# A change to a kernel

A Trainium2 kernel in Tile. Each change is traced through the code before it is run; then its result is given, and at the end why.

## The inputs

From the reference program:

~~~python
D_MODEL = 2048
BATCH = 1
SEQ = 256
DEPTH = 1
D_MIX = D_MODEL
D_FOX = D_MIX // 2
D_HGRN = D_MIX - D_FOX
FOX_HEADS = 8
FOX_HEAD_DIM = D_FOX // FOX_HEADS
HGRN_EXPAND = 128
HGRN_HEADS = D_HGRN // HGRN_EXPAND
HGRN_DV = D_HGRN // HGRN_HEADS
D_FF = 5632
CONV_WIDTH = 3
PLE_DIM = 256
Q_BLOCK = 128
CHUNK = 64
EPS = 1e-6
OFF_FOX_K = D_FOX
OFF_FOX_V = 2 * D_FOX
OFF_FOX_F = 3 * D_FOX
OFF_HG_Q = OFF_FOX_F + FOX_HEADS
OFF_HG_F = OFF_HG_Q + D_HGRN
OFF_HG_I = OFF_HG_F + D_HGRN
OFF_HG_G = OFF_HG_I + D_HGRN
N_IN = OFF_HG_G + D_HGRN
N_MIXERS = 2
GRID_W = 64
NA_HEADS = 16
NA_HEAD_DIM = D_MODEL // NA_HEADS
WIN_H = 8
WIN_W = 16
ML_PROJ_FACTOR = 2
ML_INNER = ML_PROJ_FACTOR * D_MODEL
ML_HEADS = 4
ML_HEAD_DIM = ML_INNER // ML_HEADS
ML_QKV_BLOCK = 4
ML_CONV_K = 4
ML_CHUNK = 64
MLP_HIDDEN = 4 * D_MODEL
RMS_EPS = 1e-6
LN_EPS = 1e-5
_drawn_inputs = setup_inputs
def setup_inputs(seed=0):
    out = dict(first_inputs(seed))
    for name, value in second_inputs(seed + 1).items():
        if name != "x":
            out[name + "_2"] = value
    return out
def setup_inputs(seed=0):
    import zlib
    import numpy as np
    out = dict(_drawn_inputs(seed))
    spreads = {}
    factors = {'g_mix_pre': 3.326,
     'g_hgrn_out': 8.0,
     'g_mix_post': 7.411,
     'g_ffn_pre': 7.154,
     'conv_b': 7.525,
     'g_ffn_post': 8.0,
     'g_ple_in': 8.0,
     'g_ple_post': 8.0,
     'norm_mix_2': 8.0,
     'norm_mlp_2': 13.58,
     'na_q_gain_2': 8.0,
     'na_k_gain_2': 8.0,
     'na_rel_bias_2': 5.902}
    for name, (base, spread) in spreads.items():
        noise = np.random.default_rng([zlib.crc32(name.encode()), seed]).standard_normal(out[name].shape)
        drawn = base * np.exp(spread * noise) if base else spread * noise
        out[name] = __import__('jax').numpy.asarray(drawn.astype(out[name].dtype))
    for name, factor in factors.items():
        out[name] = (out[name] * factor).astype(out[name].dtype)
    return out
~~~

## The kernel

This version passes the check below. Parts that the changes do not touch are left out, as marked.

~~~python
import math
from contextlib import ExitStack
import concourse.bass as bass
import concourse.tile as tile
from concourse import mybir
from concourse._compat import with_exitstack
F32 = mybir.dt.float32
F32R = mybir.dt.float32r
U8 = mybir.dt.uint8
AF = mybir.ActivationFunctionType
ALU = mybir.AluOpType
AX = mybir.AxisListType.X
P = 128
T = 256
D = 2048
KD = D // P
DF = 5632
HID = 8192
N_IN = 7176
# ... lines 20 to 25 stand in the diff
C_QG = C_CB + 88
C_KG = C_QG + 1
C_BF = C_KG + 1
# ... lines 29 to 35 stand in the diff
    nc = tc.nc
    PSUM = bass.MemoryType.PSUM
    cp = ctx.enter_context(tc.tile_pool(name="cp", bufs=1))
    sp = ctx.enter_context(tc.tile_pool(name="sp", bufs=4))
# ... lines 40 to 74 stand in the diff
            t = xp.tile([P, 4, 512], F32R, name="xt")
            out_.append(t)
        return out_
    def xk(tiles, k):
        return tiles[k // 4][:, k % 4, :]
    def put(dst, a, n, src):
# ... lines 81 to 187 stand in the diff
            fg = s1.tile([P, H * T], F32, name="fg")
            q = s1.tile([P, H * T], F32, name="q")
            kk = s1.tile([P, H * T], F32, name="kk")
            cu = s1.tile([P, H * T], F32, name="cu")
# ... lines 192 to 199 stand in the diff
            nc.scalar.activation(t1, t1, AF.Ln, bias=1.0)
            nc.vector.scalar_tensor_tensor(kk, fg, 0.0, t1, ALU.max, ALU.add)
# ... lines 202 to 213 stand in the diff
                    ps = aux.tile([P, 512], F32, name="ps")
                    for j in range(2):
                        o = (2 * hp + j) * T
                        for b in range(2):
                            sl = slice(o + b * P, o + (b + 1) * P)
                            nc.tensor.matmul(ps[:, j * T + b * P:j * T + (b + 1) * P], lhs[:, sl], rhs[:, sl], start=True, stop=True)
                    m = lv[:, li * P:(li + 1) * P]
                    for b, so in ((0, 0), (1, 256)):
                        nc.vector.copy_predicated(S[:, 2 * hp:2 * hp + 2, so:so + P], m.unsqueeze(1).to_broadcast([P, 2, P]),
                                                  ps.rearrange("p (j b t) -> p j b t", j=2, b=2)[:, :, b, :])
            end = blk(cu)[:, :, 63:64]
            E = s1.tile([P, H * T], F32, name="E", bufs=2)
            nc.vector.tensor_sub(blk(E), end.to_broadcast([P, 4 * H, 64]), blk(cu))
# ... lines 227 to 229 left out
            E2 = s1.tile([P, H * T], F32, name="E", bufs=2)
# ... lines 231 to 237 left out
            ps = aux.tile([P, 512], F32, name="ps")
# ... lines 239 to 241 left out
            for li in range(1, 7):
# ... lines 243 to 246 left out
                if b > 1:
                    E = s1.tile([P, H * T], F32, name="E", bufs=2)
# ... lines 249 to 254 left out
                else:
                    E = s1.tile([P, H * T], F32, name="E", bufs=2)
                    nc.scalar.activation(seg(E)[:, :, 1, :], seg(gl)[:, :, 1, :], AF.Exp)
                    nc.scalar.copy(seg(QK)[:, :, 0, :], seg(kk)[:, :, 0, :])
                    nc.vector.tensor_mul(seg(QK)[:, :, 1, :], seg(q)[:, :, 1, :], seg(E)[:, :, 1, :])
                products(QK, QK, li)
            products(kk, q, 7)
            for tt in range(2):
                po = aux.tile([P, 512], F32, name="ps")
                for h in range(H):
                    o, hs = po[:, h * P:(h + 1) * P], slice(h * P, (h + 1) * P)
                    if tt == 0:
                        nc.tensor.matmul(o, S[:, h, 0:P], iv[:, 0, hs], start=True, stop=True)
                    else:
                        nc.tensor.matmul(o, S[:, h, P:2 * P], iv[:, 0, hs], start=True, stop=False)
# ... lines 270 to 276 stand in the diff
                nc.vector.tensor_mul(y3(y), y3(po), r[:, :H].unsqueeze(2).to_broadcast([P, H, P]))
                nc.vector.tensor_mul(y3(y), y3(y), vc[:, C_GH:C_GH + P].unsqueeze(1).to_broadcast([P, H, P]))
                nc.vector.tensor_mul(y, y, sg[:, tt, :])
                pt = aux.tile([P, 512], F32, name="ps")
                for h in range(H):
                    nc.tensor.transpose(pt[:, h * P:(h + 1) * P], y[:, h * P:(h + 1) * P], ident)
                hi = AT[2 + g][:, :, tt * P:(tt + 1) * P]
                nc.scalar.copy(hi, y3(pt))
                nc.vector.tensor_sub(AT[2 + g][:, :, T + tt * P:T + (tt + 1) * P], y3(pt), hi.bitcast(F32))
        vf = s1.tile([P, 2, 1032], F32, name="vf")
        ls = s1.tile([P, 2, 8], F32, name="ls")
        cq = s1.tile([P, 2, 8], F32, name="cq")
# ... lines 289 to 295 stand in the diff
            nc.scalar.activation(t, f, AF.Abs)
            nc.scalar.activation(t, t, AF.Exp, scale=-1.0)
            nc.scalar.activation(t, t, AF.Ln, bias=1.0)
            nc.vector.scalar_tensor_tensor(ls, f, 0.0, t, ALU.min, ALU.subtract)
            ps = aux.tile([P, 512], F32, name="ps")
            nc.tensor.matmul(ps[:, :8], tri, ls[:, 0, :], start=True, stop=True)
            nc.tensor.matmul(ps[:, 8:16], ones, ls[:, 0, :], start=True, stop=False)
            nc.tensor.matmul(ps[:, 8:16], tri, ls[:, 1, :], start=False, stop=True)
            nc.vector.tensor_copy(cq.rearrange("p h n -> p (h n)"), ps[:, :16])
            ps = aux.tile([P, 512], F32, name="ps")
            nc.tensor.matmul(ps[:8, :P], ls[:, 0, :], tri, start=True, stop=True)
            nc.tensor.matmul(ps[:8, P:T], ls[:, 0, :], ones, start=True, stop=False)
            nc.tensor.matmul(ps[:8, P:T], ls[:, 1, :], tri, start=False, stop=True)
            nc.vector.tensor_scalar_mul(cT, ps[:8, :T], -1.0)
# ... lines 310 to 317 stand in the diff
                t = s1.tile([P, 384], F32, name="pr", bufs=2)
                mx = sp.tile([P, 2], F32, name="mx")
                sm = sp.tile([P, 2], F32, name="sm")
                ps = aux.tile([P, 512], F32, name="ps")
                for qt, n, a in ((0, P, 0), (1, T, P)):
                    o = ps[:, a:a + n]
# ... lines 324 to 326 left out
                    nc.vector.scalar_tensor_tensor(s, o, cq[:, qt, hd:hd + 1], cs[:, K_MSK + T - n:K_MSK + T], ALU.add, ALU.add)
                    nc.vector.reduce_max(mx[:, qt:qt + 1], s, axis=AX, negate=True)
                    nc.scalar.activation(s, s, AF.Exp, bias=mx[:, qt:qt + 1], accum_out=sm[:, qt:qt + 1])
# ... lines 330 to 332 left out
                pt = aux.tile([P, 512], F32, name="ps")
                for b in range(3):
                    nc.tensor.transpose(pt[:, b * P:(b + 1) * P], t[:, b * P:(b + 1) * P], ident)
                pT = s1.tile([P, 384], F32, name="pT", bufs=2)
                nc.scalar.copy(pT, pt[:, :384])
                po = aux.tile([P, 512], F32, name="ps")
                hs = slice(hd * P, (hd + 1) * P)
                nc.tensor.matmul(po[:, :P], vf[:, 0, hs], pT[:, :P], start=True, stop=True)
                nc.tensor.matmul(po[:, P:T], vf[:, 0, hs], pT[:, P:T], start=True, stop=False)
                nc.tensor.matmul(po[:, P:T], vf[:, 1, hs], pT[:, T:], start=False, stop=True)
                put(xk(AT, hd), 0, T, po[:, :T])
        hgrn(0)
        hgrn(1)
        fox_vf()
        for hp in range(4):
# ... lines 348 to 477 stand in the diff
                tk = s3.tile([P, 2, 512], F32, name="tk", bufs=1)
                def evac(h, ps, tk=tk):
                    sh = sp.tile([P, 8], F32, name="ss")
                    for a in range(4):
                        j = s3.tile([P, P], F32, name="junk")
                        nc.scalar.activation(j, ps[:, a * P:(a + 1) * P], AF.Square, scale=rs[h][:, :1], accum_out=sh[:, a:a + 1])
                    r = rstd_of(sh[:, :4], 4, 1.0 / P)
# ... lines 485 to 491 stand in the diff
                        for h in range(2):
                            hd = 2 * ap_ + a
                            nc.tensor.transpose(pt[:, a * T + h * P:a * T + (h + 1) * P], tk[:, h, hd * P:(hd + 1) * P], ident)
                    nc.scalar.mul(hT[:, 2 * ap_:2 * ap_ + 2, :].rearrange("p a t -> p (a t)"), pt, vc[:, gcol:gcol + 1])
                qk.append(hT)
            for a in range(4):
                hd = 4 * ch + a
                bt = s3.tile([P, 512], F32, name="bt")
                nc.sync.dma_start(bt, na_bias[hd])
                ps = aux.tile([P, 512], F32, name="ps")
# ... lines 502 to 508 left out
                for qt in range(2):
                    nc.scalar.activation(t[:, qt, :], t[:, qt, :], AF.Exp, bias=mx[:, qt:qt + 1], accum_out=sm[:, qt:qt + 1])
# ... lines 511 to 513 left out
                pt = aux.tile([P, 512], F32, name="ps")
                for kt in range(2):
                    for qt in range(2):
                        nc.tensor.transpose(pt[:, kt * T + qt * P:kt * T + (qt + 1) * P], t[:, qt, kt * P:(kt + 1) * P], ident)
                pT = s3.tile([P, 512], F32, name="pT")
                nc.scalar.copy(pT, pt)
                po = aux.tile([P, 512], F32, name="ps")
                for kt in range(2):
# ... lines 522 to 570 stand in the diff
    i = np.arange(P)
    c[:, K_ID:K_ID + P] = np.eye(P)
# ... lines 573 to 579 stand in the diff
        m[:, n] = (s == t) if b == 0 else (s // (2 * b) == t // (2 * b)) & (s % (2 * b) < b) & (t % (2 * b) >= b)
    return c, m.reshape(P, -1)
def _arrays(inputs):
    import numpy as np
    g = {k: np.asarray(v) for k, v in inputs.items()}
    col = lambda a: a.reshape(-1, P).T
    vec = np.zeros((P, N_VEC), np.float32)
    for c, n in ((C_GIN, "g_mix_pre"), (C_GFFN, "g_ffn_pre"), (C_GPLE, "g_ple_in"), (C_GNA, "norm_mix_2"), (C_GMLP, "norm_mlp_2")):
        vec[:, c:c + KD] = col(g[n][0])
    for j in range(3):
        vec[:, C_CW + j * 88:C_CW + (j + 1) * 88] = col(g["conv_w"][0, j])
    vec[:, C_CB:C_CB + 88] = col(g["conv_b"][0])
    vec[:, C_QG] = g["na_q_gain_2"][0]
    vec[:, C_KG] = g["na_k_gain_2"][0]
    vec[:, C_BF:C_BF + 8] = g["b_fox_f"][0][None, :]
    vec[:, C_GH:C_GH + P] = g["g_hgrn_out"][0][None, :]
    rel = g["na_rel_bias_2"][0]
    t = np.arange(T)
    r, c = t // 64, t % 64
    start = np.clip(c - 8, 0, 48)
    dr = r[None, :] - r[:, None] + 7
    dc = c[None, :] - c[:, None]
    inside = (c[None, :] >= start[:, None]) & (c[None, :] < start[:, None] + 16)
# ... lines 603 to 615 stand in the diff
    from concourse.bass_utils import run_bass_kernel_spmd
    nc = bacc.Bacc("TRN2", target_bir_lowering=False, num_devices=1)
    arrays, args = {}, []
    for name, a in _arrays(inputs).items():
        a = np.ascontiguousarray(a)
        arrays[f"in_{name}"] = a
        args.append(nc.dram_tensor(f"in_{name}", a.shape, mybir.dt.from_np(a.dtype), kind="ExternalInput").ap())
    args.append(nc.dram_tensor("out_h", (T, D), F32, kind="ExternalOutput").ap())
# ... lines 624 to 626 left out
    return r.results[0]["out_h"].reshape(1, T, D)
~~~

## The check

Each version is built for the chip and then run in the instruction-level simulator with its race detector on. The run must end, and the outputs must be finite and agree with the reference within bounds. A version can fail by a data race, a semaphore race, a deadlock, NaN or inf, wrong values, a read of memory that it has not written, or a refusal by the build. The simulator fills memory that was never written with NaN and refuses most reads of bytes that still belong to an earlier tile. Tile gives a tile its slot at its first write; tiles of one tag take their slots in the order in which the code first writes them, while other ready work may be reordered; a deadlock over slots is found when the kernel is built.

## Change 1, to the kernel above

~~~diff
--- before.py
+++ after.py
@@ -20,6 +20,7 @@
 EPS = 1e-6
 NEG = -1e30
 LEVELS = (64, 32, 16, 8, 4, 2, 1, 0)
+H4 = 4 * T
 C_GIN, C_GFFN, C_GPLE, C_GNA, C_GMLP = 0, 16, 32, 48, 64
 C_CW = 80
 C_CB = C_CW + 3 * 88
@@ -29,7 +30,38 @@
 C_GH = C_BF + 8
 N_VEC = C_GH + 128
 K_ID, K_TRI, K_ONE, K_MSK, K_RST = 0, 128, 256, 384, 640
-N_CST = K_RST + 512
+N_CST = K_RST + T
+FFN_PHASES = ((0, 12), (12, 12), (24, 12), (36, 8))
+MLP_PHASES = ((0, 12), (12, 12), (24, 12), (36, 12), (48, 12), (60, 4))
+def _groups():
+    kd = list(range(KD))
+    chunks = [[(c * 512, 512)] for c in range(4)]
+    g = {}
+    a = []
+    for i in range(2):
+        a += [([(5128 + i * 512, 512)], kd), ([(6152 + i * 512, 512)], kd)]
+        a += [([(c + i * 512 + d * T, T)], kd) for c in (4104, 3080) for d in range(2)]
+    a += [([(2048 + c * 344, 344)], kd) for c in range(3)]
+    for i in range(4):
+        a += [([(i * T, T)], kd), ([(1024 + i * T, T)], kd)]
+    g["w_in"] = a
+    g["w_out"] = [(c, list(range(8, 16)) + list(range(8))) for c in chunks]
+    a = [([(0, T), (DF, T)], kd)]
+    for f in range(2, DF // P, 2):
+        a += [([(f * P, T)], kd), ([(DF + f * P, T)], kd)]
+    g["w_up"] = a
+    g["w_down"] = [(c, list(range(f, f + n))) for f, n in FFN_PHASES for c in chunks]
+    g["w_gate"] = [(c, kd) for c in chunks]
+    g["w_proj"] = [(c, [0, 1]) for c in chunks]
+    g["w_qkv"] = [([(w * D + c * 512, 512)], kd) for c in range(4) for w in (2, 0, 1)]
+    g["w_o"] = [(c, kd) for c in chunks]
+    g["w1"] = [([(0, 512)], kd)] + [([(f * P, T)], kd) for f in range(4, HID // P, 2)]
+    g["w2"] = [(c, list(range(f, f + n))) for f, n in MLP_PHASES for c in chunks]
+    return g
+def _blocks(cols, ks):
+    cn = sum(n for _, n in cols)
+    per = 2048 // cn
+    return [(a, min(per, len(ks) - a)) for a in range(0, len(ks), per)], cn
 @with_exitstack
 def kernel_body(ctx: ExitStack, tc: tile.TileContext, x, p_t, w_in, w_out, g_mix_post, w_up, w_down,
                            g_ffn_post, w_gate, w_proj, g_ple_post, w_qkv, w_o, w1, w2, na_bias, vec, cst, lvl, out, stop=99):
@@ -40,35 +72,48 @@
     xp = ctx.enter_context(tc.tile_pool(name="xp", bufs=8))
     rawp = ctx.enter_context(tc.tile_pool(name="rawp", bufs=2))
     wp = ctx.enter_context(tc.tile_pool(name="wp", bufs=6))
-    mm = ctx.enter_context(tc.tile_pool(name="mm", bufs=5, space=PSUM))
-    aux = ctx.enter_context(tc.tile_pool(name="aux", bufs=3, space=PSUM))
+    mm = ctx.enter_context(tc.tile_pool(name="mm", bufs=2, space=PSUM))
+    aux = ctx.enter_context(tc.tile_pool(name="aux", bufs=4, space=PSUM))
     cs = cp.tile([P, N_CST], F32, name="cs")
     vc = cp.tile([P, N_VEC], F32, name="vc")
     lv = cp.tile([P, len(LEVELS) * P], U8, name="lv")
     eps = cp.tile([P, 1], F32, name="eps")
-    nc.sync.dma_start(cs[:, :K_TRI], cst[:, :K_TRI])
-    nc.sync.dma_start(vc, vec)
+    nc.scalar.dma_start(cs[:, :K_TRI], cst[:, :K_TRI])
+    nc.scalar.dma_start(vc[:, :C_CW], vec[:, :C_CW])
     nc.gpsimd.memset(eps, EPS)
     ident = cs[:, K_ID:K_ID + P]
     def high():
         return tc.high_priority(offset=4000)
-    def weights(w, k0, kn, c0, cn):
-        per, sub = 2048 // cn, 1024 // cn
-        for a in range(0, kn, per):
-            n = min(per, kn - a)
-            raw = rawp.tile([P, per, cn], F32, name="raw")
-            r0 = (k0 + a) * P
-            with high():
-                nc.sync.dma_start(raw[:, :n, :], w[r0:r0 + n * P, c0:c0 + cn].rearrange("(k p) c -> p k c", p=P))
-            for b in range(0, n, sub):
-                m = min(sub, n - b)
-                hi = wp.tile([P, sub, cn], F32R, name="hi")
-                lo = wp.tile([P, sub, cn], F32R, name="lo")
+    srcs = {"w_in": w_in, "w_out": w_out, "w_up": w_up, "w_down": w_down, "w_gate": w_gate, "w_proj": w_proj,
+            "w_qkv": w_qkv, "w_o": w_o, "w1": w1, "w2": w2}
+    todo = {k: list(v) for k, v in _groups().items()}
+    at = dict.fromkeys(srcs, 0)
+    def weights(name, hook=None):
+        cols, ks = todo[name].pop(0)
+        blocks, cn = _blocks(cols, ks)
+        offs = []
+        for _, n in blocks:
+            offs.append(at[name])
+            at[name] += P * n * cn
+        def tiles():
+            sub = 1024 // cn
+            for (_, n), o in zip(blocks, offs):
+                raw = rawp.tile([P, 2048], F32, name="raw")
                 with high():
-                    nc.scalar.copy(hi[:, :m, :], raw[:, b:b + m, :])
-                    nc.vector.tensor_sub(lo[:, :m, :], raw[:, b:b + m, :], hi[:, :m, :].bitcast(F32))
-                for j in range(m):
-                    yield hi[:, j, :], lo[:, j, :]
+                    nc.sync.dma_start(raw[:, :n * cn], srcs[name][o:o + P * n * cn].rearrange("(p f) -> p f", p=P))
+                if hook:
+                    hook.pop(0)()
+                for b in range(0, n, sub):
+                    m = min(sub, n - b)
+                    hi = wp.tile([P, 1024], F32R, name="hi")
+                    lo = wp.tile([P, 1024], F32R, name="lo")
+                    src = raw[:, b * cn:(b + m) * cn]
+                    with high():
+                        nc.scalar.copy(hi[:, :m * cn], src)
+                        nc.vector.tensor_sub(lo[:, :m * cn], src, hi[:, :m * cn].bitcast(F32))
+                    for j in range(m):
+                        yield hi[:, j * cn:(j + 1) * cn], lo[:, j * cn:(j + 1) * cn]
+        return tiles()
     def xtiles(n):
         out_ = []
         for _ in range(n):
@@ -81,107 +126,118 @@
         hi = dst[:, a:a + n]
         nc.scalar.copy(hi, src)
         nc.vector.tensor_sub(dst[:, T + a:T + a + n], src, hi.bitcast(F32))
-    def xform(parts, cn, evac):
-        acc = []
-        for _ in range(2):
-            t = mm.tile([P, 512], F32, name="acc")
-            acc.append(t)
-        n = len(parts)
-        for i, (xt, it) in enumerate(parts):
+    def xform(xs, it, cn, evac, lead=0, pre=None):
+        acc = mm.tile([P, 2, 512], F32, name="acc")
+        n = len(xs)
+        ws = {}
+        for i in range(n + lead):
+            if i < n:
+                if pre:
+                    pre(i)
+                ws[i] = next(it)
+            for h, j in ((0, i), (1, i - lead)):
+                if not 0 <= j < n:
+                    continue
+                wh, wl = ws[j]
+                xh, xl = xs[j][:, h * P:(h + 1) * P], xs[j][:, T + h * P:T + (h + 1) * P]
+                o = acc[:, h, :cn]
+                nc.tensor.matmul(o, xh, wh, start=(j == 0), stop=False)
+                nc.tensor.matmul(o, xh, wl, start=False, stop=False)
+                nc.tensor.matmul(o, xl, wh, start=False, stop=(j == n - 1))
+                if j == n - 1:
+                    evac(h, o)
+    def wform(xs, it, evac):
+        acc = mm.tile([P, 2, 512], F32, name="acc")
+        n = len(xs)
+        for i, x_ in enumerate(xs):
             wh, wl = next(it)
-            for h in range(2):
-                xh, xl = xt[:, h * P:(h + 1) * P], xt[:, T + h * P:T + (h + 1) * P]
-                nc.tensor.matmul(acc[h][:, :cn], xh, wh, start=(i == 0), stop=False)
-                nc.tensor.matmul(acc[h][:, :cn], xh, wl, start=False, stop=False)
-                nc.tensor.matmul(acc[h][:, :cn], xl, wh, start=False, stop=(i == n - 1))
-        for h in range(2):
-            evac(h, acc[h][:, :cn])
-    def wform(parts, nf, evac):
-        acc = []
-        for _ in range(nf):
-            t = mm.tile([P, 512], F32, name="acc")
-            acc.append(t)
-        n = len(parts)
-        for i, (xt, it) in enumerate(parts):
-            wh, wl = next(it)
-            for f in range(nf):
-                fs = slice(f * P, (f + 1) * P)
+            for f in range(2):
+                fs, o = slice(f * P, (f + 1) * P), acc[:, f, :]
                 if i == n - 1:
-                    nc.tensor.matmul(acc[f][:, T:], wl[:, fs], xt[:, :T], start=False, stop=False)
-                    nc.tensor.matmul(acc[f], wh[:, fs], xt, start=(n == 1), stop=True)
+                    nc.tensor.matmul(o[:, T:], wl[:, fs], x_[:, :T], start=False, stop=False)
+                    nc.tensor.matmul(o, wh[:, fs], x_, start=False, stop=True)
                 else:
-                    nc.tensor.matmul(acc[f], wh[:, fs], xt, start=(i == 0), stop=False)
-                    nc.tensor.matmul(acc[f][:, T:], wl[:, fs], xt[:, :T], start=False, stop=False)
-        for f in range(nf):
-            evac(f, acc[f])
-    def parts_of(tiles, ks, it):
-        return [(xk(tiles, k), it) for k in ks]
+                    nc.tensor.matmul(o, wh[:, fs], x_, start=(i == 0), stop=False)
+                    nc.tensor.matmul(o[:, T:], wl[:, fs], x_[:, :T], start=False, stop=False)
+        evac(acc)
+    def ktiles(tiles, ks):
+        return [xk(tiles, k) for k in ks]
+    def add_halves(pool, dst, ps):
+        r = pool.tile([P, 2, T], F32, name="right")
+        nc.scalar.copy(r, ps[:, :, T:])
+        nc.vector.tensor_add(dst, ps[:, :, :T], r)
     def rstd_of(ss, n, scale):
         r = sp.tile([P, 16], F32, name="rstd")
         nc.scalar.activation(r[:, :n], ss, AF.Sqrt, scale=scale, bias=eps)
         nc.vector.reciprocal(r[:, :n], r[:, :n])
         return r
-    def sumsq(junkp, dst, src):
+    def sumsq(junkp, dst, src, name="junk"):
         n = src.shape[-1]
-        j = junkp.tile([P, n], F32, name="junk")
+        j = junkp.tile([P, n], F32, name=name)
         nc.scalar.activation(j, src, AF.Square, accum_out=dst)
     def total(ss4):
         t = sp.tile([P, 1], F32, name="tot")
         nc.vector.reduce_sum(t, ss4, axis=AX)
         return t
-    def diag_of(r):
-        d = sp.tile([P, P], F32, name="diag", bufs=2)
-        nc.vector.tensor_scalar_mul(d, ident, r)
-        return d
-    def transpose_in(src, half, diag, gcol, tiles):
-        for g in range(4):
+    def transpose_in(src, half, c, gcol, tiles):
+        ps = aux.tile([P, 512], F32, name="ps")
+        for j in range(4):
+            nc.tensor.transpose(ps[:, j * P:(j + 1) * P], src[:, c * 512 + j * P:c * 512 + (j + 1) * P], ident)
+        a = half * P
+        for j in range(4):
+            k = 4 * c + j
+            dst = xk(tiles, k)
+            hi, gc = dst[:, a:a + P], vc[:, gcol + k:gcol + k + 1]
+            sj = ps[:, j * P:(j + 1) * P]
+            nc.scalar.mul(hi, sj, gc)
+            nc.vector.scalar_tensor_tensor(dst[:, T + a:T + a + P], sj, gc, hi.bitcast(F32), ALU.mult, ALU.subtract)
+    XT = xtiles(4)
+    tri, ones = cs[:, K_TRI:K_TRI + P], cs[:, K_ONE:K_ONE + P]
+    rx = cp.tile([P, 2], F32, name="rx")
+    rrow = cp.tile([P, T], F32, name="rrow")
+    rrowq = cp.tile([P, T], F32, name="rrowq")
+    xin = []
+    for _ in range(2):
+        t = xp.tile([P, D], F32, name="xt")
+        xin.append(t)
+    def load_x(c):
+        for h in range(2):
+            with high():
+                nc.sync.dma_start(xin[h][:, c * 512:(c + 1) * 512], x[h * P:(h + 1) * P, c * 512:(c + 1) * 512])
+    with tc.tile_pool(name="s1", bufs=1) as s1:
+        def load_rest():
+            lf = s1.tile([P, H4], F32, name="E", bufs=2)
+            nc.sync.dma_start(cs[:, K_TRI:], cst[:, K_TRI:])
+            nc.sync.dma_start(vc[:, C_CW:], vec[:, C_CW:])
+            nc.sync.dma_start(lf, lvl)
+            nc.gpsimd.tensor_copy(lv, lf)
+        def enter(i):
+            if i % 4 == 0:
+                for h in range(2):
+                    transpose_in(xin[h], h, i // 4, C_GIN, XT)
+        def in_w(evac):
+            wform(ktiles(XT, range(KD)), weights("w_in"), evac)
+        def in_x(cn, evac, **kw):
+            xform(ktiles(XT, range(KD)), weights("w_in", kw.pop("hook", None)), cn, evac, **kw)
+        def x_stats():
+            for h in range(2):
+                ss = sp.tile([P, 8], F32, name="ss")
+                for c in range(4):
+                    sumsq(s1, ss[:, c:c + 1], xin[h][:, c * 512:(c + 1) * 512], "y")
+                r = rstd_of(total(ss[:, :4]), 1, 1.0 / D)
+                nc.vector.tensor_copy(rx[:, h:h + 1], r[:, :1])
+        def x_rows():
             ps = aux.tile([P, 512], F32, name="ps")
-            for j in range(4):
-                k = 4 * g + j
-                o = ps[:, j * P:(j + 1) * P]
-                if diag is None:
-                    nc.tensor.transpose(o, src[:, k * P:(k + 1) * P], ident)
-                else:
-                    nc.tensor.matmul(o, src[:, k * P:(k + 1) * P], diag, start=True, stop=True)
-            for j in range(4):
-                k = 4 * g + j
-                dst = xk(tiles, k)
-                a = half * P
-                hi, gc = dst[:, a:a + P], vc[:, gcol + k:gcol + k + 1]
-                s = ps[:, j * P:(j + 1) * P]
-                nc.scalar.mul(hi, s, gc)
-                nc.vector.scalar_tensor_tensor(dst[:, T + a:T + a + P], s, gc, hi.bitcast(F32), ALU.mult, ALU.subtract)
-    XT = xtiles(4)
-    with tc.tile_pool(name="s0", bufs=1) as s0:
-        x0 = s0.tile([P, 2, D], F32, name="x0")
-        for h in range(2):
-            for c in range(4):
-                nc.sync.dma_start(x0[:, h, c * 512:(c + 1) * 512], x[h * P:(h + 1) * P, c * 512:(c + 1) * 512])
-        nc.sync.dma_start(cs[:, K_TRI:], cst[:, K_TRI:])
-        lf = s0.tile([P, len(LEVELS) * P], F32, name="lf")
-        nc.sync.dma_start(lf, lvl)
-        nc.gpsimd.tensor_copy(lv, lf)
-        for h in range(2):
-            ss = sp.tile([P, 8], F32, name="ss")
-            for c in range(4):
-                sumsq(s0, ss[:, c:c + 1], x0[:, h, c * 512:(c + 1) * 512])
-            r = rstd_of(total(ss[:, :4]), 1, 1.0 / D)
-            transpose_in(x0[:, h, :], h, diag_of(r[:, :1]), C_GIN, XT)
-    AT = xtiles(4)
-    tri, ones = cs[:, K_TRI:K_TRI + P], cs[:, K_ONE:K_ONE + P]
-    with tc.tile_pool(name="s1", bufs=1) as s1:
-        def in_w(c0, nf, evac):
-            wform(parts_of(XT, range(KD), weights(w_in, 0, KD, c0, nf * P)), nf, evac)
-        def in_x(c0, cn, evac):
-            xform(parts_of(XT, range(KD), weights(w_in, 0, KD, c0, cn)), cn, evac)
-        def both(dst, ps, scale=1.0):
-            r = s1.tile([P, T], F32, name="right", bufs=2)
-            if scale == 1.0:
-                nc.scalar.copy(r, ps[:, T:])
-                nc.vector.tensor_add(dst, ps[:, :T], r)
-            else:
-                nc.scalar.mul(r, ps[:, T:], scale)
-                nc.vector.scalar_tensor_tensor(dst, ps[:, :T], scale, r, ALU.mult, ALU.add)
+            for h in range(2):
+                d = s1.tile([P, P], F32, name="y")
+                nc.vector.tensor_scalar_mul(d, ident, rx[:, h:h + 1])
+                nc.tensor.matmul(ps[:, h * P:(h + 1) * P], ones, d, start=True, stop=True)
+            nc.scalar.copy(rrow, ps[:, :T])
+            nc.scalar.mul(rrowq, ps[:, :T], 128 ** -0.5)
+        def both(dst, ps, row_):
+            add_halves(s1, dst, ps)
+            nc.vector.tensor_mul(dst, dst, row_.unsqueeze(1).to_broadcast([P, 2, T]))
+        AT = xtiles(4)
         def hgrn(g):
             H = 4
             blk = lambda t: t.rearrange("p (n b) -> p n b", b=64)
@@ -192,8 +248,18 @@
             iv = s1.tile([P, 2, 512], F32, name="iv")
             sg = s1.tile([P, 2, 512], F32, name="sg")
             S = s1.tile([P, H, 384], F32, name="S")
+            pair = lambda t, d: t[:, 2 * d * T:2 * (d + 1) * T].rearrange("p (f t) -> p f t", f=2)
+            ev_i = lambda h, ps: nc.scalar.mul(iv[:, h, :], ps, rx[:, h:h + 1])
+            if g == 0:
+                load_x(0)
+                in_x(512, ev_i, pre=enter, hook=[lambda: load_x(1), lambda: load_x(2), lambda: load_x(3), load_rest])
+                x_stats()
+                x_rows()
+            else:
+                in_x(512, ev_i)
+            in_x(512, lambda h, ps: nc.scalar.activation(sg[:, h, :], ps, AF.Silu, scale=rx[:, h:h + 1]))
             for d in range(2):
-                in_w(4104 + g * 512 + d * T, 2, lambda f, ps, d=d: both(fg[:, (2 * d + f) * T:(2 * d + f + 1) * T], ps))
+                in_w(lambda ps, d=d: both(pair(fg, d), ps, rrow))
             t1 = s1.tile([P, H * T], F32, name="E", bufs=2)
             nc.scalar.activation(t1, fg, AF.Abs)
             nc.scalar.activation(t1, t1, AF.Exp, scale=-1.0)
@@ -202,12 +268,10 @@
             nc.scalar.activation(kk, kk, AF.Exp, scale=-1.0)
             gl = fg
             nc.vector.scalar_tensor_tensor(gl, fg, 0.0, t1, ALU.min, ALU.subtract)
-            for a in range(0, H * T, 512):
-                nc.vector.tensor_tensor_scan(cu[:, a:a + 512], cs[:, K_RST:], gl[:, a:a + 512], 0.0, ALU.mult, ALU.add)
+            for a in range(0, H * T, T):
+                nc.vector.tensor_tensor_scan(cu[:, a:a + T], cs[:, K_RST:], gl[:, a:a + T], 0.0, ALU.mult, ALU.add)
             for d in range(2):
-                in_w(3080 + g * 512 + d * T, 2, lambda f, ps, d=d: both(q[:, (2 * d + f) * T:(2 * d + f + 1) * T], ps))
-            in_x(5128 + g * 512, 512, lambda h, ps: nc.scalar.copy(iv[:, h, :], ps))
-            in_x(6152 + g * 512, 512, lambda h, ps: nc.scalar.activation(sg[:, h, :], ps, AF.Silu))
+                in_w(lambda ps, d=d: both(pair(q, d), ps, rrow))
             nc.gpsimd.memset(S, 0.0)
             def products(lhs, rhs, li):
                 for hp in range(2):
@@ -270,7 +334,7 @@
                         nc.tensor.matmul(o, S[:, h, 2 * P:], iv[:, 1, hs], start=False, stop=True)
                 ss = sp.tile([P, 8], F32, name="ss")
                 for h in range(H):
-                    sumsq(s1, ss[:, h:h + 1], po[:, h * P:(h + 1) * P])
+                    sumsq(s1, ss[:, h:h + 1], po[:, h * P:(h + 1) * P], "y")
                 r = rstd_of(ss[:, :H], H, 1.0 / P)
                 y = s1.tile([P, 512], F32, name="y")
                 y3 = lambda t: t.rearrange("p (h d) -> p h d", h=H)
@@ -289,7 +353,7 @@
         cT = s1.tile([8, T], F32, name="cT")
         def fox_vf():
             for c in range(3):
-                in_x(2048 + c * 344, 344, lambda h, ps, c=c: nc.scalar.copy(vf[:, h, c * 344:(c + 1) * 344], ps))
+                in_x(344, lambda h, ps, c=c: nc.scalar.mul(vf[:, h, c * 344:(c + 1) * 344], ps, rx[:, h:h + 1]))
             f = s1.tile([P, 2, 8], F32, name="f8")
             t = s1.tile([P, 2, 8], F32, name="t8")
             nc.vector.tensor_add(f, vf[:, :, 1024:], vc[:, C_BF:C_BF + 8].unsqueeze(1).to_broadcast([P, 2, 8]))
@@ -310,8 +374,8 @@
         def fox(hp):
             q = s1.tile([P, 2, T], F32, name="qf")
             k = s1.tile([P, 2, T], F32, name="kf")
-            in_w(hp * T, 2, lambda f, ps: both(q[:, f, :], ps, 128 ** -0.5))
-            in_w(1024 + hp * T, 2, lambda f, ps: both(k[:, f, :], ps))
+            in_w(lambda ps: both(q, ps, rrowq))
+            in_w(lambda ps: both(k, ps, rrow))
             for j in range(2):
                 hd = 2 * hp + j
                 sel = ident[:8, hd:hd + 1].to_broadcast([8, P])
@@ -348,130 +412,156 @@
             fox(hp)
     rp = ctx.enter_context(tc.tile_pool(name="rp", bufs=1))
     hh = rp.tile([P, 2, D], F32, name="hh")
-    mixp = ExitStack()
-    mp = mixp.enter_context(tc.tile_pool(name="mp", bufs=1))
-    s2 = mixp.enter_context(tc.tile_pool(name="s2", bufs=2))
+    part = ExitStack()
+    mp = part.enter_context(tc.tile_pool(name="mp", bufs=1))
+    s2 = part.enter_context(tc.tile_pool(name="s2", bufs=2))
     mix = mp.tile([P, 2, D], F32, name="mix")
     for h in range(2):
         nc.sync.dma_start(hh[:, h, :], x[h * P:(h + 1) * P, :])
-    def row(g):
-        t = mp.tile([P, D], F32, name="row")
-        nc.sync.dma_start(t, g.partition_broadcast(P))
+    def row(g, c):
+        t = s2.tile([P, 512], F32, name="row")
+        nc.sync.dma_start(t, g[c * 512:(c + 1) * 512].partition_broadcast(P))
         return t
-    def residual(h, ss, nss=None):
-        r = rstd_of(total(ss[h][:, :4]), 1, 1.0 / D)
-        n = sp.tile([P, 8], F32, name="nss")
-        for c in range(4):
-            s = slice(c * 512, (c + 1) * 512)
-            nc.vector.scalar_tensor_tensor(hh[:, h, s], mix[:, h, s], r[:, :1], hh[:, h, s], ALU.mult, ALU.add)
-            sumsq(rp, n[:, c:c + 1], hh[:, h, s])
-        return n
     def new_ss():
         o = []
         for _ in range(2):
             t = sp.tile([P, 8], F32, name="ss")
             o.append(t)
         return o
-    gr = row(g_mix_post)
+    def cols(c):
+        return slice(c * 512, (c + 1) * 512)
+    def add_mix(h, c, r):
+        nc.vector.scalar_tensor_tensor(hh[:, h, cols(c)], mix[:, h, cols(c)], r[:, :1], hh[:, h, cols(c)], ALU.mult, ALU.add)
+    def to_next(h, ss, gcol, tiles, rs, scaled=False):
+        r = rstd_of(total(ss[h][:, :4]), 1, 1.0 / D)
+        n = sp.tile([P, 8], F32, name="nss")
+        for c in range(4):
+            add_mix(h, c, r)
+            sumsq(rp, n[:, c:c + 1], hh[:, h, cols(c)])
+            if not scaled:
+                transpose_in(hh[:, h, :], h, c, gcol, tiles)
+        r = rstd_of(total(n[:, :4]), 1, 1.0 / D)
+        if scaled:
+            for c in range(4):
+                m = mix[:, h, cols(c)]
+                if c % 2:
+                    nc.scalar.mul(m, hh[:, h, cols(c)], r[:, :1])
+                else:
+                    nc.vector.tensor_scalar_mul(m, hh[:, h, cols(c)], r[:, :1])
+                transpose_in(mix[:, h, :], h, c, gcol, tiles)
+        rs.append(r)
+    LEAD = 6
     ss = new_ss()
-    order = list(range(8, 16)) + list(range(8))
+    XT = xtiles(4)
+    rs = []
     for c in range(4):
-        def evac(h, ps, c=c):
-            s = slice(c * 512, (c + 1) * 512)
+        gr = row(g_mix_post, c)
+        def evac(h, ps, c=c, gr=gr):
             sumsq(rp, ss[h][:, c:c + 1], ps)
-            nc.vector.tensor_mul(mix[:, h, s], ps, gr[:, s])
-        ita, itb = weights(w_out, 8, 8, c * 512, 512), weights(w_out, 0, 8, c * 512, 512)
-        xform(parts_of(AT, range(8, 16), ita) + parts_of(AT, range(8), itb), 512, evac)
-    XT = xtiles(4)
-    for h in range(2):
-        n = residual(h, ss)
-        r = rstd_of(total(n[:, :4]), 1, 1.0 / D)
-        transpose_in(hh[:, h, :], h, diag_of(r[:, :1]), C_GFFN, XT)
+            nc.vector.tensor_mul(mix[:, h, cols(c)], ps, gr)
+            if c == 3:
+                to_next(h, ss, C_GFFN, XT, rs, scaled=True)
+        xform(ktiles(AT, list(range(8, 16)) + list(range(8))), weights("w_out"), 512, evac, LEAD if c == 3 else 0)
     def dump():
-        mixp.close()
+        part.close()
         for h in range(2):
             nc.sync.dma_start(out[h * P:(h + 1) * P, :], hh[:, h, :])
     if stop == 1:
         return dump()
-    gr = row(g_ffn_post)
     ss = new_ss()
-    def conv(ps, ft, dst):
-        r = s2.tile([P, T], F32, name="right")
-        u = s2.tile([P, T], F32, name="u")
+    def conv(u, ft, dst):
         cw = lambda j: vc[:, C_CW + j * 88 + ft:C_CW + j * 88 + ft + 1]
-        nc.scalar.copy(r, ps[:, T:])
-        nc.vector.tensor_add(u, ps[:, :T], r)
         nc.scalar.activation(dst, u, AF.Identity, scale=cw(2), bias=vc[:, C_CB + ft:C_CB + ft + 1])
         nc.vector.scalar_tensor_tensor(dst[:, 1:], u[:, :T - 1], cw(1), dst[:, 1:], ALU.mult, ALU.add)
         nc.vector.scalar_tensor_tensor(dst[:, 2:], u[:, :T - 2], cw(0), dst[:, 2:], ALU.mult, ALU.add)
-    phases = ((0, 12), (12, 12), (24, 12), (36, 8))
-    for pi, (f0, fn) in enumerate(phases):
+    def put2(tiles, k, src):
+        d = tiles[k // 4][:, k % 4:k % 4 + 2, :]
+        nc.scalar.copy(d[:, :, :T], src)
+        nc.vector.tensor_sub(d[:, :, T:], src, d[:, :, :T].bitcast(F32))
+    def by_tokens(xs, it, use):
+        tk = s2.tile([P, 2, 512], F32, name="tk", bufs=1)
+        xform(xs, it, 512, lambda h, ps: nc.scalar.copy(tk[:, h, :], ps), lead=LEAD)
+        for i in range(2):
+            pt = aux.tile([P, 512], F32, name="ps")
+            for j in range(2):
+                for h in range(2):
+                    nc.tensor.transpose(pt[:, j * T + h * P:j * T + (h + 1) * P], tk[:, h, (2 * i + j) * P:(2 * i + j + 1) * P], ident)
+            use(i, pt.rearrange("p (j t) -> p j t", j=2))
+    def gated(f, HT, f0):
+        sgt = s2.tile([P, 2, T], F32, name="sgt")
+        def gate(u):
+            for j in range(2):
+                conv(u[:, j, :], f + j, sgt[:, j, :])
+            nc.scalar.activation(sgt, sgt, AF.Silu)
+        def up(u):
+            t = s2.tile([P, 2, T], F32, name="cu")
+            for j in range(2):
+                conv(u[:, j, :], 44 + f + j, t[:, j, :])
+            nc.vector.tensor_mul(t, t, sgt)
+            put2(HT, f - f0, t)
+        if f == 0:
+            by_tokens(ktiles(XT, range(KD)), weights("w_up"), lambda i, u: (gate, up)[i](u))
+        else:
+            for g in (gate, up):
+                def ev(ps, g=g):
+                    u = s2.tile([P, 2, T], F32, name="u")
+                    add_halves(s2, u, ps)
+                    g(u)
+                wform(ktiles(XT, range(KD)), weights("w_up"), ev)
+    for pi, (f0, fn) in enumerate(FFN_PHASES):
         HT = xtiles(fn // 4)
         for f in range(f0, f0 + fn, 2):
-            sgt = s2.tile([P, 2, T], F32, name="sgt")
-            def ev_gate(j, ps, f=f, sgt=sgt):
-                conv(ps, f + j, sgt[:, j, :])
-                nc.scalar.activation(sgt[:, j, :], sgt[:, j, :], AF.Silu)
-            def ev_up(j, ps, f=f, sgt=sgt, HT=HT, f0=f0):
-                t = s2.tile([P, T], F32, name="cu")
-                conv(ps, 44 + f + j, t)
-                nc.vector.tensor_mul(t, t, sgt[:, j, :])
-                put(xk(HT, f + j - f0), 0, T, t)
-            wform(parts_of(XT, range(KD), weights(w_up, 0, KD, f * P, T)), 2, ev_gate)
-            wform(parts_of(XT, range(KD), weights(w_up, 0, KD, DF + f * P, T)), 2, ev_up)
+            gated(f, HT, f0)
+        last = pi == len(FFN_PHASES) - 1
+        if last:
+            XT = xtiles(4)
+            rs = []
         for c in range(4):
+            if last:
+                gr = row(g_ffn_post, c)
             def evac(h, ps, c=c, pi=pi):
-                s = slice(c * 512, (c + 1) * 512)
+                m = mix[:, h, cols(c)]
                 if pi == 0:
-                    nc.scalar.copy(mix[:, h, s], ps)
+                    nc.scalar.copy(m, ps)
                 else:
-                    nc.vector.tensor_add(mix[:, h, s], mix[:, h, s], ps)
-                if pi == len(phases) - 1:
-                    sumsq(rp, ss[h][:, c:c + 1], mix[:, h, s])
-                    nc.vector.tensor_mul(mix[:, h, s], mix[:, h, s], gr[:, s])
-            xform(parts_of(HT, range(fn), weights(w_down, f0, fn, c * 512, 512)), 512, evac)
-    XT = xtiles(4)
-    rs = []
-    for h in range(2):
-        n = residual(h, ss)
-        rs.append(rstd_of(total(n[:, :4]), 1, 1.0 / D))
-        transpose_in(hh[:, h, :], h, None, C_GPLE, XT)
+                    nc.vector.tensor_add(m, m, ps)
+                if last:
+                    sumsq(rp, ss[h][:, c:c + 1], m)
+                    nc.vector.tensor_mul(m, m, gr)
+                    if c == 3:
+                        to_next(h, ss, C_GPLE, XT, rs)
+            xform(ktiles(HT, range(fn)), weights("w_down"), 512, evac, LEAD if last and c == 3 else 0)
     if stop == 2:
         return dump()
-    gr = row(g_ple_post)
     ss = new_ss()
-    pe = s2.tile([P, 2, T], F32, name="pe", bufs=1)
+    pe = s2.tile([P, 2, T], F32, name="tk", bufs=1)
     nc.sync.dma_start(pe, p_t.rearrange("(k p) t -> p k t", p=P))
     PT = s2.tile([P, 2, 512], F32R, name="PT", bufs=1)
     nc.scalar.copy(PT[:, :, :T], pe)
     nc.vector.tensor_sub(PT[:, :, T:], pe, PT[:, :, :T].bitcast(F32))
+    xs, XT, rg, rs = ktiles(XT, range(KD)), xtiles(4), rs, []
     for c in range(4):
-        s = slice(c * 512, (c + 1) * 512)
+        gr = row(g_ple_post, c)
         e = s2.tile([P, 2, 512], F32, name="e", bufs=1)
-        it = weights(w_proj, 0, 2, c * 512, 512)
-        xform([(PT[:, k, :], it) for k in range(2)], 512, lambda h, ps: nc.vector.tensor_copy(e[:, h, :], ps))
-        def evac(h, ps, c=c, s=s, e=e):
+        xform([PT[:, 0, :], PT[:, 1, :]], weights("w_proj"), 512, lambda h, ps: nc.vector.tensor_copy(e[:, h, :], ps))
+        def evac(h, ps, c=c, e=e, gr=gr):
             g = s2.tile([P, 512], F32, name="gate")
-            nc.scalar.activation(g, ps, AF.Sigmoid, scale=rs[h][:, :1])
+            nc.scalar.activation(g, ps, AF.Sigmoid, scale=rg[h][:, :1])
             nc.vector.tensor_mul(g, g, e[:, h, :])
             sumsq(rp, ss[h][:, c:c + 1], g)
-            nc.vector.tensor_mul(mix[:, h, s], g, gr[:, s])
-        xform(parts_of(XT, range(KD), weights(w_gate, 0, KD, c * 512, 512)), 512, evac)
-    XT = xtiles(4)
-    rs = []
-    for h in range(2):
-        n = residual(h, ss)
-        rs.append(rstd_of(total(n[:, :4]), 1, 1.0 / D))
-        transpose_in(hh[:, h, :], h, None, C_GNA, XT)
+            nc.vector.tensor_mul(mix[:, h, cols(c)], g, gr)
+            if c == 3:
+                to_next(h, ss, C_GNA, XT, rs)
+        xform(xs, weights("w_gate"), 512, evac, LEAD if c in (0, 3) else 0)
+    part.close()
     if stop == 3:
         return dump()
-    mixp.close()
     AT = xtiles(4)
     with tc.tile_pool(name="s3", bufs=2) as s3:
         for ch in range(4):
             vv = s3.tile([P, 2, 512], F32, name="vv")
-            xform(parts_of(XT, range(KD), weights(w_qkv, 0, KD, 2 * D + ch * 512, 512)), 512,
-                  lambda h, ps: nc.scalar.mul(vv[:, h, :], ps, rs[h][:, :1]))
+            xform(ktiles(XT, range(KD)), weights("w_qkv"), 512, lambda h, ps: nc.scalar.mul(vv[:, h, :], ps, rs[h][:, :1]),
+                  LEAD if ch == 0 else 0)
             qk = []
             for w, gcol in ((0, C_QG), (1, C_KG)):
                 hT = s3.tile([P, 4, T], F32, name=f"hT{w}", bufs=1)
@@ -485,7 +575,7 @@
                     nc.vector.tensor_scalar_mul(r[:, :4], r[:, :4], rs[h][:, :1])
                     v3 = lambda t: t.rearrange("p (a d) -> p a d", a=4)
                     nc.vector.tensor_mul(v3(tk[:, h, :]), v3(ps), r[:, :4].unsqueeze(2).to_broadcast([P, 4, P]))
-                xform(parts_of(XT, range(KD), weights(w_qkv, 0, KD, w * D + ch * 512, 512)), 512, evac)
+                xform(ktiles(XT, range(KD)), weights("w_qkv"), 512, evac)
                 for ap_ in range(2):
                     pt = aux.tile([P, 512], F32, name="ps")
                     for a in range(2):
@@ -522,49 +612,57 @@
                     nc.tensor.matmul(po[:, :T], vv[:, kt, a * P:(a + 1) * P], pT[:, kt * T:(kt + 1) * T], start=(kt == 0), stop=(kt == 1))
                 put(xk(AT, hd), 0, T, po[:, :T])
     nss = new_ss()
+    XT = xtiles(4)
+    rs = []
     for c in range(4):
         def evac(h, ps, c=c):
-            s = slice(c * 512, (c + 1) * 512)
-            nc.vector.tensor_add(hh[:, h, s], ps, hh[:, h, s])
-            sumsq(rp, nss[h][:, c:c + 1], hh[:, h, s])
-        xform(parts_of(AT, range(KD), weights(w_o, 0, KD, c * 512, 512)), 512, evac)
-    XT = xtiles(4)
-    rs = []
-    for h in range(2):
-        r = rstd_of(total(nss[h][:, :4]), 1, 1.0 / D)
-        nc.vector.tensor_mul(r[:, 1:2], r[:, 0:1], r[:, 0:1])
-        rs.append(r)
-        transpose_in(hh[:, h, :], h, None, C_GMLP, XT)
+            nc.vector.tensor_add(hh[:, h, cols(c)], ps, hh[:, h, cols(c)])
+            transpose_in(hh[:, h, :], h, c, C_GMLP, XT)
+            sumsq(rp, nss[h][:, c:c + 1], hh[:, h, cols(c)])
+            if c == 3:
+                r = rstd_of(total(nss[h][:, :4]), 1, 1.0 / D)
+                nc.vector.tensor_mul(r[:, 1:2], r[:, 0:1], r[:, 0:1])
+                rs.append(r)
+        xform(ktiles(AT, range(KD)), weights("w_o"), 512, evac, LEAD if c == 3 else 0)
     if stop == 4:
         return dump()
-    mp = mixp.enter_context(tc.tile_pool(name="mp2", bufs=1))
-    s2 = mixp.enter_context(tc.tile_pool(name="s4", bufs=2))
+    mp = part.enter_context(tc.tile_pool(name="mp2", bufs=1))
+    s2 = part.enter_context(tc.tile_pool(name="s4", bufs=2))
     mix = mp.tile([P, 2, D], F32, name="mix")
-    NP = 6
-    phases = [(12 * i, min(12, 64 - 12 * i)) for i in range(NP)]
-    for pi, (f0, fn) in enumerate(phases):
+    def square(f, HT, f0):
+        def use(i, u):
+            a = s2.tile([P, 2, T], F32, name="a")
+            nc.scalar.activation(a, u, AF.Relu)
+            nc.vector.tensor_mul(a, a, a)
+            put2(HT, f + 2 * i - f0, a)
+        if f == 0:
+            by_tokens(ktiles(XT, range(KD)), weights("w1"), use)
+        else:
+            def ev(ps):
+                a = s2.tile([P, 2, T], F32, name="u")
+                add_halves(s2, a, ps)
+                nc.vector.scalar_tensor_tensor(a, a, 0.0, a, ALU.max, ALU.mult)
+                put2(HT, f - f0, a)
+            wform(ktiles(XT, range(KD)), weights("w1"), ev)
+    for pi, (f0, fn) in enumerate(MLP_PHASES):
         HT = xtiles(fn // 4)
-        for f in range(f0, f0 + fn, 2):
-            def ev(j, ps, f=f, HT=HT, f0=f0):
-                r = s2.tile([P, T], F32, name="right")
-                a = s2.tile([P, T], F32, name="u")
-                nc.scalar.copy(r, ps[:, T:])
-                nc.vector.tensor_add(a, ps[:, :T], r)
-                nc.vector.scalar_tensor_tensor(a, a, 0.0, a, ALU.max, ALU.mult)
-                put(xk(HT, f + j - f0), 0, T, a)
-            wform(parts_of(XT, range(KD), weights(w1, 0, KD, f * P, T)), 2, ev)
+        for f in [0] * (pi == 0) + list(range(f0 + 4 * (pi == 0), f0 + fn, 2)):
+            square(f, HT, f0)
+        last = pi == len(MLP_PHASES) - 1
         for c in range(4):
             def evac(h, ps, c=c, pi=pi):
-                s = slice(c * 512, (c + 1) * 512)
+                m = mix[:, h, cols(c)]
                 if pi == 0:
-                    nc.scalar.copy(mix[:, h, s], ps)
+                    nc.scalar.copy(m, ps)
                 else:
-                    nc.vector.tensor_add(mix[:, h, s], mix[:, h, s], ps)
-                if pi == NP - 1:
-                    nc.vector.scalar_tensor_tensor(hh[:, h, s], mix[:, h, s], rs[h][:, 1:2], hh[:, h, s], ALU.mult, ALU.add)
-                    nc.sync.dma_start(out[h * P:(h + 1) * P, s], hh[:, h, s])
-            xform(parts_of(HT, range(fn), weights(w2, f0, fn, c * 512, 512)), 512, evac)
-    mixp.close()
+                    nc.vector.tensor_add(m, m, ps)
+                if last:
+                    add_mix(h, c, rs[h][:, 1:2])
+                    nc.sync.dma_start(out[h * P:(h + 1) * P, cols(c)], hh[:, h, cols(c)])
+            xform(ktiles(HT, range(fn)), weights("w2"), 512, evac)
+    part.close()
+_ARGS = ("x", "p_t", "w_in", "w_out", "g_mix_post", "w_up", "w_down", "g_ffn_post", "w_gate", "w_proj", "g_ple_post", "w_qkv",
+         "w_o", "w1", "w2", "na_bias", "vec", "cst", "lvl")
 def _constants():
     import numpy as np
     c = np.zeros((P, N_CST), np.float32)
@@ -573,7 +671,7 @@
     c[:, K_TRI:K_TRI + P] = i[:, None] <= i[None, :]
     c[:, K_ONE:K_ONE + P] = 1.0
     c[:, K_MSK + P:K_MSK + 2 * P] = np.where(i[:, None] >= i[None, :], 0.0, NEG)
-    c[:, K_RST:] = np.arange(512) % 64 != 0
+    c[:, K_RST:] = np.arange(T) % 64 != 0
     m = np.zeros((P, len(LEVELS), P), np.float32)
     s, t = i[:, None], i[None, :]
     for n, b in enumerate(LEVELS):
@@ -603,13 +701,22 @@
     bias = np.where(inside[None], rel[:, dr, np.clip(dc + 15, 0, 30)], np.float32(NEG))
     bias = np.ascontiguousarray(bias.reshape(16, 2, P, T).transpose(0, 2, 1, 3).reshape(16, P, 512))
     cst, lvl = _constants()
-    return {
-        "x": g["x"][0], "p_t": np.ascontiguousarray(g["p"][0, 0].T), "w_in": g["w_in"][0], "w_out": g["w_out"][0],
-        "g_mix_post": g["g_mix_post"][0], "w_up": g["w_up"][0], "w_down": g["w_down"][0], "g_ffn_post": g["g_ffn_post"][0],
-        "w_gate": g["w_ple_gate"][0], "w_proj": g["w_ple_proj"][0], "g_ple_post": g["g_ple_post"][0],
-        "w_qkv": g["na_w_qkv_2"][0], "w_o": g["na_w_o_2"][0], "w1": g["mlp_w1_2"][0], "w2": g["mlp_w2_2"][0],
-        "na_bias": bias, "vec": vec, "cst": cst, "lvl": lvl,
-    }
+    groups = _groups()
+    def packed(w, name):
+        parts = []
+        for cols, ks in groups[name]:
+            for a, n in _blocks(cols, ks)[0]:
+                k = [w[i * P:(i + 1) * P] for i in ks[a:a + n]]
+                b = np.stack([np.concatenate([m[:, c:c + w_] for c, w_ in cols], axis=1) for m in k], axis=1)
+                parts.append(b.reshape(-1))
+        return np.concatenate(parts)
+    src = {"w_in": "w_in", "w_out": "w_out", "w_up": "w_up", "w_down": "w_down", "w_gate": "w_ple_gate", "w_proj": "w_ple_proj",
+           "w_qkv": "na_w_qkv_2", "w_o": "na_w_o_2", "w1": "mlp_w1_2", "w2": "mlp_w2_2"}
+    o = {"x": g["x"][0], "p_t": np.ascontiguousarray(g["p"][0, 0].T), "g_mix_post": g["g_mix_post"][0],
+         "g_ffn_post": g["g_ffn_post"][0], "g_ple_post": g["g_ple_post"][0]}
+    o.update((k, packed(g[n][0], k)) for k, n in src.items())
+    o.update(na_bias=bias, vec=vec, cst=cst, lvl=lvl)
+    return {k: o[k] for k in _ARGS}
 def kernel(**inputs):
     import numpy as np
     import concourse.bacc as bacc
~~~

### Trace

1. The diff in order:
- Constants: `H4`, `N_CST = K_RST + T`, the phase tuples, `_groups`, `_blocks`.
- Pools: `mm` bufs 5 to 2, `aux` bufs 3 to 4. `cs` and `vc` are loaded in two pieces.
- `weights`: weights come from packed 1-D DRAM, through tags `raw`, `hi`, `lo`, with an optional `hook`.
- `xform` and `wform`: `acc` becomes [P,2,512]; `lead` and `pre` are added.
- `xin`, `load_x`, `load_rest`, `x_stats`, `x_rows`, `rx`, `rrow`, `rrowq` replace the `s0` block; `AT` moves.
- `hgrn`: new order of projections, `ev_i`, scan by T columns, tag `y` for `sumsq`.
- `fox_vf` and `fox`: scaled by `rx`, `rrow`, `rrowq`.
- The FFN, PLE, NA and MLP parts: `to_next`, `by_tokens`, `put2`, `LEAD`, per-chunk `row`.
- Host side: reset mask of T columns, packed weights, argument order by `_ARGS`.

2. PSUM space. An `acc` of [P,2,512] F32 is 4096 bytes, two banks; two of them make 4 banks. `aux` has 4 tiles of 2048 bytes, 4 banks. The sum is 8, which is what the Trainium skill's PSUM page gives per partition. Each matmul output `acc[:, h, :cn]` or `acc[:, f, :]` stays in one bank.

3. Accumulation flags. In `wform`, i = 0 issues `start=(i == 0)` over all 512 columns, then adds `wl` to `o[:, T:]`. i = 7 adds both. i = 15 adds `wl` first, then the full product with `stop=True`. In `xform` with lead 6 and n = 16, at i = 6 half 0 runs j = 6 and half 1 runs j = 0 with its own start. The halves lie in different banks, so does one start clear the other's bits? It does not, because a zero region is one bank. The last trip is i = 21, half 1, j = 15.

4. Weight slots under lead. For cn = 512 a `hi` tile holds two k. At i = 12 the live entries are k = 6 to 12, tiles 3 to 6, four of six slots. For cn = 344, per = 5 and sub = 2: blocks of 5, 5, 5, 1, at most 1720 of 2048 columns. That fits.

5. Packing against consumption. For `w_in` the list gives 5128, 6152, 4104 twice, 3080 twice per g; `hgrn` consumes iv, sg, fg twice, q twice. The offsets match OFF_HG_I, OFF_HG_G, OFF_HG_F, OFF_HG_Q = 5128, 6152, 4104, 3080. Then come 3 blocks of 344 and the fox pairs. `w_up` begins with a joint group for f = 0, then a gate and an up group for f = 2 to 44... the range ends at 42, because DF // P is 44; the last phase (36, 8) also ends at 42. `w1` begins with 512 columns, then f = 4 to 62; the MLP loop makes 0, then 4, 6, ..., 62. The host stacks on axis 1, giving P by n by cn, as the device's `"(p f) -> p f"` reads.

6. First group's loads. `load_x(0)` comes first. At i = 0 `enter` transposes chunk 0, then `next(it)` loads block 0 and pops `load_x(1)`. At i = 4 chunk 1 is transposed, already loaded in program order; at i = 12 chunk 3, loaded by the third hook. Four blocks pop four hooks. `ident` and `vc[:, :C_CW]`, columns 0 to 79, are loaded at the top, and C_GIN is column 0. Every operand of `transpose_in` therefore has an earlier writer.

7. `xt` slots. First writes run xin 2, XT 4, then AT[2], AT[3]: eight. AT[0] needs a ninth, which is free once `x_stats` and the transposes have read `xin`. Later, XT plus AT make eight at `w_out`, and `xs` plus the new XT make eight at `w_gate`. No cycle arises.

8. New name `rx`: who writes it before its first read? It is made by `rx = cp.tile([P, 2], F32, name="rx")`. The only write in the printed code is in `x_stats`: `nc.vector.tensor_copy(rx[:, h:h + 1], r[:, :1])`. The first read is in `ev_i`: `nc.scalar.mul(iv[:, h, :], ps, rx[:, h:h + 1])`. In `hgrn(0)` the order is `load_x(0)`, then `in_x(512, ev_i, pre=enter, hook=[...])`, then `x_stats()`, then `x_rows()`. Does `xform` delay the evacuation past `x_stats`? It does not: with n = 16 and lead = 0, at i = 15 both halves have j = 15 and `if j == n - 1: evac(h, o)` runs inline. So `ev_i(0)` and `ev_i(1)` are traced before `in_x` returns.

9. Could an earlier call fill `rx`? The hooks are three `load_x` and `load_rest`; `load_rest` writes `lf`, `cs`, `vc`, `lv` only. `enter` writes XT only. No memset of `rx` is printed. `hgrn(0)` is the first call of the body after `fox` is defined. The left-out lines lie in later code, after `kk` and `cu`, so none stands between the tile and this read.

10. Could dependency tracking turn the order round? Dependencies follow traced order, so a read traced before the write makes the write wait for the read. The `high()` priority covers only the x and raw loads and the hi/lo split, and would not make a later write the source of an earlier read. Both columns of `rx` are read unwritten, 128 partitions each, on every schedule. Had the read been let through, NaN would spread into `iv` and the outputs.

11. Remaining places, briefly. `rrow` is read in `both` after `x_rows` and is safe. `rstd` with 4 slots: in `to_next` at the gate, rg 2, one transient and one kept make four, and `rg[0]` is finished before half 1 asks for more. `lf` is [P,1024], equal to 8 levels times 128. The scan walks 4 trips of 256 with a 256-wide mask, a multiple of 64. `gated` receives at most one PSUM tensor input per VectorE instruction. These close.

12. Forecast. One fault is certain and comes very early: the first evacuation of `iv` takes its per-partition scale from `rx`, which no instruction has yet written. It precedes any output and any NaN reaching one, so the refusal of a read of unwritten memory should be met first.

Verdict before the run: it reads memory that it has not written, or goes out of bounds (chance of passing: 4 in 100).

### Result

The version read memory that it had not written, or went out of bounds.

~~~text
RuntimeError: Attempt to read data for sbuf tensor rx_87 (id: 14) accessed memory that's uninitialized
~~~

## Trying a fix

Step 8 already found this fault: the message's rx_87 (id: 14) is the tile `rx`, read through `ev_i`. A repair must trace `x_stats` after the third hook's `load_x(3)` and before `in_x` evacuates; the fourth hook is such a place.

~~~diff
--- before.py
+++ after.py
@@ -253,6 +253,5 @@
             if g == 0:
                 load_x(0)
-                in_x(512, ev_i, pre=enter, hook=[lambda: load_x(1), lambda: load_x(2), lambda: load_x(3), load_rest])
-                x_stats()
+                in_x(512, ev_i, pre=enter, hook=[lambda: load_x(1), lambda: load_x(2), lambda: load_x(3), lambda: (load_rest(), x_stats())])
                 x_rows()
             else:
~~~

The fourth hook runs at i = 12, after all four chunks of `xin` have been loaded in traced order, and both evacuations follow at i = 15, so both columns of `rx` are written first. `x_rows` stays behind `load_rest`, which loads `ones`. `x_stats` issues no matmul and takes no PSUM, and its `y` tiles follow one another in one slot, so a deadlock is unlikely. The remaining risk is a later fault that the early stop hid. Chance of passing: 87 in 100.

The patched version passed the check.

The pass confirms that the unwritten read is gone and that no second fault stood behind it in the check; the patched version was not run on a chip. The patch cures the fault: `x_stats()` is now traced inside the fourth hook, ahead of both inline evacuations, and nothing of the change is given up. `x_rows()` stays after `in_x`, which suffices because `rrow` is first read later, in `both`. The word "must" in the proposal is too strong: `iv` could also be evacuated unscaled and multiplied by `rx` after `x_stats()` (not run).

## Why change 1 failed

The deciding rule comes from the message: a per-partition scale read from bytes that no earlier instruction wrote is refused. Before the change the row factor of `x` entered through `diag_of` in `transpose_in`, ahead of every `w_in` projection, and `iv` was evacuated with a plain `nc.scalar.copy`.

A chip would be harmed too, by the code's order: `iv` of the first group would be scaled by whatever those SBUF bytes held (not run).

The trace in hindsight. Step 8 decided it, by placing the inline `evac(h, o)` ahead of `x_stats()`; steps 9 and 10 closed the two ways out, another writer and a reordering. The run settles the choice left in steps 10 and 12: the unwritten read was refused before any NaN reached an output. Step 9 is wrong in saying that `enter` writes XT only: `transpose_in`, which it calls, also writes its PSUM tile `ps`. Neither write touches `rx`, so the step's conclusion stands.

To carry over. Check that every tile is written, in program order, before its first read. Where a callback makes that read, such as an evacuation that takes a scale, the read stands where the callback runs; a write traced after the call that runs the callback has returned comes too late.
